# A change to a kernel

A Trainium2 kernel in raw Bass. Each change is traced through the code before it is run; then its result is given, and at the end why.

## The inputs

From the reference program:

~~~python
D_MODEL = 1024
BATCH = 1
SEQ = 256
DEPTH = 2
SGU_CHUNK = 128
SGU_GROUPS = 4
SGU_WIDTH = 512
SGU_GROUP_W = SGU_WIDTH // SGU_GROUPS
SSM_WIDTH = 512
SSM_GROUP = 16
SSM_GROUPS = SSM_WIDTH // SSM_GROUP
SSM_STATE = 64
DT_MIN = 0.001
DT_MAX = 0.1
ATT_HEADS = 8
HEAD_DIM = 64
ATT_WIDTH = ATT_HEADS * HEAD_DIM
MOBA_BLOCK = 256
MOBA_TOPK = 3
Q_CHUNK = 128
N_BRANCH = 3
IN_COLS = 2 * SGU_WIDTH + SSM_WIDTH + 3 * ATT_WIDTH + N_BRANCH * D_MODEL
D_FF = -(-8 * D_MODEL // (3 * 256)) * 256
DN_ALPHA = (2 * DEPTH) ** 0.25
DN_BETA = (8 * DEPTH) ** -0.25
LN_EPS = 1e-5
NEG_INF = -1e30
DEPTH_2 = 1
CTX_LEN = 256
GRID_W = 64
H_M = 8
D_HM = 64
W_M = H_M * D_HM
H_R = 8
D_HR = 64
W_R = H_R * D_HR
MIX_W = W_M + W_R
W_LORA = 64
A_LORA = 64
G_LORA = 128
CONV_K = 3
CONV_CH = 2 * W_M + 3 * W_R
SECTION_WIDTHS = (W_M, W_M, W_R, W_R, W_R, W_M, W_M, 4 * H_M, W_LORA, W_LORA, A_LORA, G_LORA)
IN_COLS_2 = sum(SECTION_WIDTHS)
CHUNK = 64
N_GROUPS = 4
E_PER_GROUP = 8
def setup_inputs(seed=0):
    out = dict(first_inputs(seed))
    for name, value in second_inputs(seed + 1).items():
        if name != "x":
            out[name + "_2"] = value
    return out
def setup_inputs(seed=0):
    import zlib
    import numpy as np
    out = dict(_drawn_inputs(seed))
    spreads = {}
    factors = {'sgu_ln_g': 5.478,
     'sgu_ln_b': 7.02,
     'sgu_b': 4.491,
     'ssm_lambda_re': 64.0,
     'ssm_lambda_im': 28.896,
     'ssm_log_dt': 27.24,
     'ssm_b_re': 37.44,
     'ssm_b_im': 35.856,
     'ssm_c_re': 23.56,
     'ssm_c_im': 30.296,
     'glu_b': 25.149,
     'm_bias_i_2': 3.523,
     'm_norm_w_2': 3.095,
     'r_kk_2': 35.754,
     'r_ka_2': 3.331,
     'r_norm_w_2': 3.056,
     'r_norm_b_2': 14.485,
     'ln2_b_2': 2.823,
     'rt_g_b_2': 4.578,
     'rt_e_b_2': 12.711}
    for name, (base, spread) in spreads.items():
        noise = np.random.default_rng([zlib.crc32(name.encode()), seed]).standard_normal(out[name].shape)
        drawn = base * np.exp(spread * noise) if base else spread * noise
        out[name] = jnp.asarray(drawn.astype(out[name].dtype))
    for name, factor in factors.items():
        out[name] = (out[name] * factor).astype(out[name].dtype)
    return out
~~~

## The kernel

This version passes the check below. Parts that the changes do not touch are left out, as marked.

~~~python
import math
from contextlib import ExitStack
import numpy as np
import concourse.bass as bass
from concourse import mybir
ALU = mybir.AluOpType
ACT = mybir.ActivationFunctionType
AX_X = mybir.AxisListType.X
F32 = mybir.dt.float32
P = 128
D = 1024
DC = D // P
T = 256
TT = T // P
DEPTH = 2
BANK = 512
# ... lines 17 to 21 left out
HD = 64
# ... lines 23 to 32 left out
W_IN_ORDER = [1, 2, 0, 3, 4, 5] + list(range(6, 12))
# ... lines 34 to 40 left out
    units = [("w_in", c) for c in W_IN_ORDER]
# ... lines 42 to 46 left out
    keys = [("xT", 0), ("xT", 1), ("v", 0), ("xT", 2), ("xT", 3), ("v", 1)] + [("ssm", i) for i in range(2)]
# ... lines 48 to 85 left out
        self.name, self.times, self.groups, self.units, self.closes = name, times, groups, units, closes
# ... lines 87 to 107 left out
    def __init__(self, sem, base=0, it=0, per=0):
        self.sem, self.base, self.it, self.per, self.n = sem, base, it, per, 0
    def count(self):
        self.n += 1
        return self.it * self.per + (self.base + self.n)
# ... lines 113 to 115 left out
class Kit:
# ... lines 117 to 120 left out
        ring = [ph for ph in phases if ph.name != "pairs"]
        pairs = [ph for ph in phases if ph.name == "pairs"]
        self.ring = Tickets(ring, lambda ph: ph.units, SLOTS)
# ... lines 124 to 128 left out
        sem = lambda name: ctx.enter_context(nc.semaphore(name))
# ... lines 130 to 135 left out
        self.sem = {name: sem(name) for name in events}
        self.psum = ctx.enter_context(nc.psum_tensor("psum", [P, BANKS, BANK], F32))
        self.slot = ctx.enter_context(nc.sbuf_tensor("ring", [P, SLOTS, SLOT], F32))
    def bank(self, key):
        return self.psum[:, self.banks.at[key][0], :]
    def full(self, key):
        return self.used_up(self.closes[key]) if key in self.closes else self.bank_filled[self.banks.at[key][0]]
    def full_count(self, key, it=0, ago=0):
        if key in self.closes:
            return self.ring.value(self.closes[key], it, ago)[1] + 1
        return self.fills.value(key, it, ago)[1]
    def empty(self, key):
        return self.bank_drained[self.banks.at[key][0]]
    def empty_count(self, key, it=0):
        return self.banks.value(key, it)[1]
    def drained_count(self, key, it=0, ago=0):
        return self.banks.value(key, it, ago)[1] + 1
# ... lines 153 to 156 left out
    def landed(self, key):
        return self.slot_landed[self.ring.at[key][0]]
    def landed_count(self, key, it=0):
        _, first, per = self.landings.at[key]
        return it * (per * 16) + first * 16
# ... lines 162 to 165 left out
    def count(self, name, it=0, n=None):
        unit = 16 if name.startswith("dma_") else 1
        n = self.per[name] if n is None else n
        return it * (self.per[name] * unit) + n * unit
# ... lines 170 to 178 left out
        def par(dst, src, name="dma_params"):
            sp.dma_start(dst, src).then_inc(K.sem[name], 16)
        rows = lambda a: a[one].rearrange("a (k p) n -> p (a k) n", p=P)
        src = {"glu_w": A["glu_w"], "w_a": A["w_branch_a"], "w_b": A["w_branch_b"], "w_c": A["w_branch_c"]}
# ... lines 183 to 239 left out
def layer_tensor(pe, K):
    ident = K.ident
# ... lines 242 to 244 left out
    with pe.Fori(0, DEPTH) as l:
# ... lines 246 to 266 left out
        def tokens(name, unit, tiles=range(TT)):
# ... lines 268 to 280 left out
        for tt in range(TT):
# ... lines 282 to 287 left out
        bank = K.bank(("vec", 0))
# ... lines 289 to 292 left out
        bank = K.bank(("wT", 0))
# ... lines 294 to 345 left out
        for i in range(2):
            pe.wait_ge(K.empty(("mix", i)), K.empty_count(("mix", i), l))
            bank = pairs(K.bank(("mix", i)))
            bias = K.sgu_bias[0:1, 2 * i * P:(2 * i + 2) * P].rearrange("o (j t) -> o j t", j=2)
# ... lines 350 to 431 left out
        for tt in range(TT):
# ... lines 433 to 452 left out
        for tt in range(TT):
# ... lines 454 to 480 left out
        for tt in range(TT):
# ... lines 482 to 487 left out
def layer_scalar(act, K):
    with act.Fori(0, DEPTH) as l:
# ... lines 490 to 497 left out
        for tt in range(TT):
# ... lines 499 to 529 left out
        K.link_act = Chain(K.act_done, 0, l, ACT_LINKS)
# ... lines 531 to 534 left out
        for tt in range(TT):
# ... lines 536 to 540 left out
        for n in range(HEADS):
# ... lines 542 to 544 left out
            act.activation(K.prob[:, n % 2, 0:P], K.score[:, n % 2, 0:P], ACT.Exp, bias=K.negmax[:, n % 2, 0:1],
                           scale=HD ** -0.5, accum_out=K.rowsum[:, n % 2, 0:1])
            act.activation(K.prob[:, n % 2, P:3 * P], K.score[:, n % 2, P:3 * P], ACT.Exp,
                                    bias=K.negmax[:, n % 2, 1:2], scale=HD ** -0.5,
# ... lines 549 to 571 left out
        for tt in range(TT):
# ... lines 573 to 579 left out
        for tt in range(TT):
# ... lines 581 to 584 left out
        link = Chain(K.pool_done, 0, l, POOL_LINKS)
# ... lines 586 to 624 left out
        for tt in range(TT):
# ... lines 626 to 634 left out
def layer_vector(dve, K):
    with dve.Fori(0, DEPTH) as l:
        link = Chain(K.dve_done, 0, l, 0)
        link.per = K.dve_links
        V, sv = K.vec, K.sv
        tt_op, ts_op = dve.tensor_tensor, dve.tensor_scalar
# ... lines 641 to 715 left out
        for tt in range(TT):
# ... lines 717 to 752 left out
        for tt in range(TT):
# ... lines 754 to 813 left out
        def norm(name, key, row, done):
            for tt in range(TT):
                x = K.x_tok[:, tt, :]
                for hf in range(2):
                    part = K.x_tok[:, tt, hf * BANK:(hf + 1) * BANK]
                    dve.wait_ge(K.full((key, tt, hf)), K.full_count((key, tt, hf), l))
                    dve.scalar_tensor_tensor(out=part, in0=part, scalar=DN_ALPHA, in1=K.bank((key, tt, hf)),
                                                       op0=ALU.mult, op1=ALU.add).then_inc(K.empty((key, tt, hf)), 1)
                    dve.wait_ge(K.empty((key, tt, hf)), K.drained_count((key, tt, hf), l))
                stats(x, K.x_mv[:, tt, :], K.bn, 2)
                ts_op(K.x_mv[:, tt, 1:2], K.x_mv[:, tt, 1:2], LN_EPS, None, ALU.add).then_inc(K.sem[name + "_var"], 1)
                dve.wait_ge(K.sem["dma_ln"], K.count("dma_ln", l))
                dve.scalar_tensor_tensor(out=x, in0=x, scalar=K.x_mv[:, tt, 0:1], in1=K.ln_rows[:, row, :],
                                         op0=ALU.subtract, op1=ALU.mult).then_inc(link.sem, 1)
                link.count()
                dve.wait_ge(K.sem[name + "_std"], K.count(name + "_std", l, tt + 1))
                dve.reciprocal(K.x_std[:, tt:tt + 1], K.x_std[:, tt:tt + 1]).then_inc(link.sem, 1)
                dve.wait_ge(link.sem, link.count())
                for hf in range(2):
                    part = slice(hf * BANK, (hf + 1) * BANK)
                    dve.scalar_tensor_tensor(out=x[:, part], in0=x[:, part], scalar=K.x_std[:, tt:tt + 1],
                                             in1=K.ln_rows[:, row + 1, part], op0=ALU.mult, op1=ALU.add).then_inc(K.sem[done], 1)
# ... lines 836 to 844 left out
HH = 8
# ... lines 846 to 848 left out
HP = HH // 2
ALPHA_2 = 2.0 ** 0.25
LN_EPS_2 = 1e-6
GN_EPS = 64e-5
# ... lines 853 to 858 left out
VROWS = dict(b_ada=(0, 48), m_norm_w=(48, 4), r_w0=(52, 8), r_a0=(60, 4), r_kk=(64, 4), r_ka=(68, 4), r_bonus=(72, 4),
             r_norm_w=(76, 4), r_norm_b=(80, 4), c=(84, 8), c_ctx=(92, 8))
# ... lines 861 to 864 left out
    keys = [("bvec", 0)]
# ... lines 866 to 888 left out
    keys = []
# ... lines 890 to 913 left out
    return keys
def tail_units():
# ... lines 916 to 924 stand in the diff
PLACES = 64
TOP = 2
BLOCKS = (TOP * T + EXPERTS * (PLACES - 1)) // PLACES
PAIRS = -(-BLOCKS // 2)
def pair_units():
    return [(kind, j) for j in range(2) for kind in ("pair_in", "pair_down")]
# ... lines 931 to 933 left out
    keys = [("in", 0), ("xg", 0), ("xg", 1), ("hidT", 0), ("in", 1), ("down", 0), ("hidT", 1), ("putT", 0), ("down", 1)]
    keys += [("put", tt, hf) for hf in range(2) for tt in range(TT)]
    return keys + [None] * (-len(keys) % BANKS)
def pair_closes():
    return {("in", j): ("pair_in", j) for j in range(2)} | {("down", j): ("pair_down", j) for j in range(2)}
PAIR_EVENTS = dict(weighted=1, silu=2, hid=2, out_low=2, out_high=2)
MID_EVENTS = dict(
    dma_vec=18, dma_ctx=1, dma_lora=3, silu_c=1, mod=2, nrm_var=2, nrm_std=2, nrm=2, gate_x=1, gate_ln=1, gates_ready=1,
    rk_center=4, rv_center=4, rr_center=4, mk_center=4, mq_center=4, pick=1, gate_w=1, h_m_done=1,
    conv_mk=4, conv_mq=4, kap_sq=4, ss_root=4, kh=4, bonus_in=2, cum=8,
    expo_in=16, expo=16, masked=16, weights_m=16, h_m=4, hm_sq=4, hm_var=4, hm_std=4,
    hm_c=4, zeros=1, rows_clear=1, km=1, qm=1,
)
CHUNK_EVENTS = dict(wkv_tiles=1, decay=CHUNKS * ZS, hats=CHUNKS * ZS, inv_start=CHUNKS * ZS)
TAIL_EVENTS = dict(
# ... lines 949 to 955 stand in the diff
    for c in (0, 1, 2):
        sp.wait_ge(K.used_up(("ada", c)), K.free_count(("ada", c)))
        weights = rows(A["w_ada_2"])[:, :, c * BANK:(c + 1) * BANK]
        sp.dma_start(K.slot_like(("ada", c), weights), weights).then_inc(K.landed(("ada", c)), 16)
# ... lines 960 to 985 left out
    for kind, c in mid_units()[3:]:
        if kind == "ada":
            sp.wait_ge(K.used_up((kind, c)), K.free_count((kind, c)))
            weights = rows(A["w_ada_2"])[:, :, c * BANK:(c + 1) * BANK]
            sp.dma_start(K.slot_like((kind, c), weights), weights).then_inc(K.landed((kind, c)), 16)
# ... lines 991 to 994 left out
def mid_tensor(pe, K):
    ident = K.ident
# ... lines 997 to 1005 left out
    bank = K.bank(("bvec", 0))
# ... lines 1007 to 1011 left out
    for m in range(2):
        for i in range(4):
            unit = ("ada", 6 * m + i)
# ... lines 1015 to 1047 left out
    bank = K.bank(("lw", 0))
    product(bank, [(w[:, kc, 32:160], K.hsT[:, kc, :]) for kc in range(DC)], ("lw", 0))
    pe.wait_ge(K.empty(("la", 0)), K.empty_count(("la", 0)))
    bank = K.bank(("la", 0))
    product(bank[0:64, :], [(w[:, kc, 160:224], K.hsT[:, kc, :]) for kc in range(DC)], ("la", 0))
    pe.wait_ge(K.empty(("lg", 0)), K.empty_count(("lg", 0)))
    bank = K.bank(("lg", 0))
# ... lines 1055 to 1077 left out
        bank = K.bank(("al", c))
# ... lines 1079 to 1088 left out
        bank = K.bank(("gl", i))
# ... lines 1090 to 1098 left out
        bank = K.bank(("ss", c))
# ... lines 1100 to 1105 left out
        bank = K.bank(("mv", i))
# ... lines 1107 to 1111 left out
        bank = K.bank(("bs", i))
# ... lines 1113 to 1115 left out
    bank = K.bank(("gT", 0))
    n = Z0 + HH
    for i in range(SB):
        ins = pe.transpose(bank[:, i * n:(i + 1) * n], K.g_row[0:n, i * P:(i + 1) * P], ident[0:n, 0:n])
# ... lines 1120 to 1127 left out
        bank = K.bank(("bG", h))
# ... lines 1129 to 1140 left out
        hp = h // 2
        pe.wait_ge(K.empty(("em", hp)), K.empty_count(("em", hp)))
        bank = K.bank(("em", hp))
# ... lines 1144 to 1163 left out
    head_norm_tensor(pe, K, "hm", "hv", "h_m", "hm_sq", K.mixed[:, 0:4, :])
def head_norm_tensor(pe, K, mean, var, ready, squared, src):
    for hp in range(HP):
        pe.wait_ge(K.sem[ready], K.count(ready, 0, hp + 1))
        pe.wait_ge(K.empty((mean, hp)), K.empty_count((mean, hp)))
        bank = K.bank((mean, hp))
        pe.matmul(bank[:, 0:T], K.head_mean, src[:, hp, :], start=True, stop=True).then_inc(K.full((mean, hp)), 1)
    for hp in range(HP):
        pe.wait_ge(K.sem[squared], K.count(squared, 0, hp + 1))
        pe.wait_ge(K.empty((var, hp)), K.empty_count((var, hp)))
        bank = K.bank((var, hp))
# ... lines 1175 to 1180 left out
def mid_scalar(act, K):
    link = Chain(K.act_done, K.act_base)
# ... lines 1183 to 1186 left out
    col = lambda name, i=0, n=1: K.vec2[:, VROWS[name][0] + i:VROWS[name][0] + i + n]
# ... lines 1188 to 1195 left out
    act.wait_ge(K.sem["mod"], K.count("mod", 0, 1))
    for s in range(2):
        for q in range(4):
            act.wait_ge(K.full(("hT", s, q)), K.full_count(("hT", s, q)))
            bank = K.bank(("hT", s, q))
            for j in range(2):
                kc = 2 * q + j
                ins = act.activation(K.hsT[:, kc, s * T:(s + 1) * T], bank[:, j * T:(j + 1) * T], ACT.Identity,
                                     scale=K.mod[:, 0, DC + kc, 1 - s:2 - s], bias=K.mod[:, 0, kc, 1 - s:2 - s])
# ... lines 1205 to 1212 left out
        ins = act.activation(K.row_t[r, :], K.row_t[r, :], ACT.Ln, bias=1.0)
# ... lines 1214 to 1217 left out
    def centre(name, i, base, dst, n):
        act.wait_ge(K.full((name, i)), K.full_count((name, i)))
        bank = K.bank((name, i))
# ... lines 1221 to 1223 left out
        for j in range(2):
            c = 2 * i + j
            act.activation(dst[:, c, :], bank[:, j * T:(j + 1) * T], ACT.Copy,
                                    scale=K.taps[:, 4, base + c:base + c + 1]).then_inc(K.sem[name + "_center"], 1)
# ... lines 1228 to 1272 left out
    for hp in range(HP):
# ... lines 1274 to 1277 left out
    for hp in range(HP):
# ... lines 1279 to 1281 left out
    link = Chain(K.pool_done, K.pool_base)
# ... lines 1283 to 1315 left out
    K.pool_base = link.base + link.n
def mid_vector(dve, K):
    link = Chain(K.dve_done, K.dve_base)
    tt_op, ts_op, stt = dve.tensor_tensor, dve.tensor_scalar, dve.scalar_tensor_tensor
    col = lambda name, i=0, n=1: K.vec2[:, VROWS[name][0] + i:VROWS[name][0] + i + n]
# ... lines 1321 to 1328 left out
    bank = K.bank(("bvec", 0))
# ... lines 1330 to 1334 left out
        for tt in range(TT):
# ... lines 1336 to 1341 left out
        for tt in range(TT):
# ... lines 1343 to 1348 left out
        bank = K.bank(("mod", m))
# ... lines 1350 to 1352 left out
        ts_op(K.mod[:, m, DC:], K.mod[:, m, DC:], 1.0, None, ALU.add).then_inc(K.sem["mod"], 1)
# ... lines 1354 to 1356 left out
        ins = dve.tensor_copy(K.gate_w[:, :, Z0 * k:Z0 * k + HH], w[:, :, lo:lo + HH])
    ins.then_inc(K.sem["gate_w"], 1)
    dve.wait_ge(K.full(("lif", 0)), K.full_count(("lif", 0)))
    bank = K.bank(("lif", 0))
# ... lines 1361 to 1363 left out
        ins = ts_op(K.lf_row[r, :], bank[f, :], K.bias_f[f, :], None, ALU.add)
# ... lines 1365 to 1370 left out
        stt(out=K.lf_row[r, :], in0=K.lf_row[r, :], scalar=0.0, in1=K.row_t[r, :], op0=ALU.min, op1=ALU.subtract).then_inc(link.sem, 1)
# ... lines 1372 to 1388 left out
        ins = tt_op(K.neg_m[r, :], K.neg_G[r, :], b[r, T:], ALU.subtract)
# ... lines 1390 to 1396 left out
        bank = K.bank(key)
# ... lines 1398 to 1434 left out
        stt(out=K.kmod[:, c, :], in0=K.tmp2[:, 0, :], scalar=1.0, in1=K.kmod[:, c, :], op0=ALU.add, op1=ALU.mult).then_inc(link.sem, 1)
# ... lines 1436 to 1467 left out
        stt(out=K.aT[:, c, :], in0=K.aT[:, c, :], scalar=-1.0, in1=K.kh[:, c, :], op0=ALU.mult, op1=ALU.mult).then_inc(K.sem["kh"], 1)
# ... lines 1469 to 1481 left out
        bank = K.bank(("bs", i)).rearrange("p (k n) -> p k n", k=2)
# ... lines 1483 to 1487 left out
    for h in range(HH):
        dve.wait_ge(K.full(("bG", h)), K.full_count(("bG", h)))
        bank = K.bank(("bG", h))
# ... lines 1491 to 1501 left out
        for z in range(ZS):
            dve.wait_ge(K.sem["masked"], K.count("masked", 0, 2 * h + z + 1))
            for i in range(2):
                dve.wait_ge(K.full(("qk", h, i)), K.full_count(("qk", h, i)))
                bank = K.bank(("qk", h, i)).rearrange("p (k n) -> p k n", k=2)
                part = K.st[:, h % 2, z, 2 * i:2 * i + 2, :]
# ... lines 1508 to 1516 left out
        if h % 2:
# ... lines 1518 to 1522 left out
            dve.reciprocal(K.den_abs, K.den_abs).then_inc(link.sem, 1)
            dve.wait_ge(link.sem, link.count())
            dve.wait_ge(K.full(("num", hp)), K.full_count(("num", hp)))
            tt_op(K.guard, K.den_abs, K.bank(("num", hp)), ALU.mult).then_inc(K.empty(("num", hp)), 1)
# ... lines 1527 to 1533 stand in the diff
        ins = tt_op(K.mixed[:, hp, :], K.mixed[:, hp, :], K.mixed_gate[:, hp, :], ALU.mult)
        if hp < HP - 1:
            ins.then_inc(link.sem, 1)
            dve.wait_ge(link.sem, link.count())
# ... lines 1538 to 1544 stand in the diff
        dve.wait_ge(K.empty((mean, hp)), K.drained_count((mean, hp)))
# ... lines 1546 to 1558 stand in the diff
    dve.wait_ge(link.sem, link.count())
    dve.tensor_tensor(K.hn_c[:, hp, :], K.hn_c[:, hp, :], K.hn_v[:, hp % 2, :], ALU.mult).then_inc(link.sem, 1)
    dve.wait_ge(link.sem, link.count())
# ... lines 1562 to 1566 left out
def by_pair(bank, n=P):
    return bank[:, 0:HP * n].rearrange("p (u n) -> p u n", u=HP)
def by_two(bank, n=2):
    return bank[:, 0:HP * n * CH].rearrange("p (u n t) -> p u n t", u=HP, n=n)
HEAD_ROWS = [slice(h * HD, (h + 1) * HD) for h in range(2)]
# ... lines 1572 to 1575 left out
        bank = by_pair(K.bank(key), n * CH)
# ... lines 1577 to 1692 left out
        act.activation(t.p_inv, cum, ACT.Exp, scale=DECAY_SCALE).then_inc(K.sem["decay"], 1)
# ... lines 1694 to 1718 left out
def wkv_vector(dve, K):
    tt_op, stt = dve.tensor_tensor, dve.scalar_tensor_tensor
# ... lines 1721 to 1725 left out
        before, upto = (p[:, :, 0:CH], p[:, :, 1:CH + 1]) if z == 0 else (p[:, :, 1:CH + 1], p[:, :, 0:CH])
# ... lines 1727 to 1804 left out
def wkv_tiles_gpsimd(pool, K):
    link = Chain(K.pool_done, K.pool_base)
# ... lines 1807 to 1826 left out
    pool.iota(K.rank, pattern=[[-1, EXPERTS]], base=EXPERTS, channel_multiplier=0, allow_small_or_imprecise_dtypes=True).then_inc(link.sem, 1)
    pool.wait_ge(link.sem, link.count())
    pool.wait_ge(K.sem["h_m_done"], K.count("h_m_done"))
    for t in K.wkv:
        pool.tensor_copy(t.kr[:, :, 4, :], K.one.unsqueeze(1).broadcast_to([P, HP, CH])).then_inc(link.sem, 1)
# ... lines 1832 to 1834 left out
    K.pool_base = link.base + link.n
    pool.sem_inc(K.sem["wkv_tiles"], 1)
def tail_sync(sp, K, A):
    rows = lambda a: a[0].rearrange("(k p) n -> p k n", p=P)
    for kind, c in tail_units():
        if (kind, c) == ("wo2", 0):
# ... lines 1841 to 1843 left out
            for i, a in enumerate((A["ln1_g_2"], A["ln1_b_2"], A["ln2_g_2"], A["ln2_b_2"])):
                put(K.ln2_rows[:, i, :], a.broadcast_to([P, D]))
            for i, part in enumerate((2, 5)):
                put(K.g_bias[:, i, :], A["b_ada_2"][0:1, part * D:(part + 1) * D].broadcast_to([P, D]))
            put(K.rt_w[:, :, 0:GROUPS_E], rows(A["rt_g_2"]))
            put(K.rt_w[:, :, GROUPS_E:], rows(A["rt_e_2"]))
            put(K.rt_bias[0:1, GROUPS_E:], A["rt_e_b_2"])
        src = A["w_ada_2"] if kind == "ada" else A["w_out_2"]
        sp.wait_ge(K.used_up((kind, c)), K.free_count((kind, c)))
# ... lines 1853 to 1860 stand in the diff
            bank = K.bank((name, i))
            for kc in range(DC):
                ins = pe.matmul(bank, K.c_rows[:, kc, :], w[:, kc, :], start=kc == 0, stop=kc == DC - 1)
            ins.then_inc(K.full((name, i)), 1)
# ... lines 1865 to 1906 stand in the diff
        out = K.bank(("pos", tt))[:, 0:EXPERTS]
        if tt == 1:
            pe.matmul(out, K.ones, K.chosen[:, 0, :], start=True, stop=False)
        ins = pe.matmul(out, K.earlier, K.chosen[:, tt, :], start=tt == 0, stop=True)
        if tt == 1:
            total = K.bank(("pos", tt))[:, EXPERTS:2 * EXPERTS]
# ... lines 1913 to 1934 stand in the diff
        act.activation(K.rt_s[:, tt, 1:2], K.rt_s[:, tt, 1:2], ACT.Exp).then_inc(K.sem["rt_e2"], 1)
    for tt in range(TT):
        for hf in range(2):
            act.wait_ge(K.full(("h2", tt, hf)), K.full_count(("h2", tt, hf)))
# ... lines 1939 to 1964 stand in the diff
def tail_vector(dve, K):
    link = Chain(K.dve_done, K.dve_base)
    tt_op, ts_op, stt = dve.tensor_tensor, dve.tensor_scalar, dve.scalar_tensor_tensor
    col = lambda name, i=0, n=1: K.vec2[:, VROWS[name][0] + i:VROWS[name][0] + i + n]
    for z in range(ZS):
# ... lines 1970 to 1983 stand in the diff
        dve.wait_ge(K.full(("g1", i)), K.full_count(("g1", i)))
        tt_op(K.g_rows[:, 0, part], K.bank(("g1", i)), K.g_bias[:, 0, part], ALU.add).then_inc(K.empty(("g1", i)), 1)
        dve.wait_ge(K.empty(("g1", i)), K.drained_count(("g1", i)))
    for tt in range(TT):
        for hf in range(2):
            part = slice(hf * BANK, (hf + 1) * BANK)
            x = K.x_tok[:, tt, part]
            dve.wait_ge(K.full(("out2", tt, hf)), K.full_count(("out2", tt, hf)))
            tt_op(K.tail_t, K.bank(("out2", tt, hf)), K.g_rows[:, 0, part], ALU.mult).then_inc(K.empty(("out2", tt, hf)), 1)
# ... lines 1993 to 2017 stand in the diff
    dve.wait_ge(K.full(("rt", tt)), K.full_count(("rt", tt)))
    bank = K.bank(("rt", tt))
    G, E = GROUPS_E, EXPERTS
    lg, le, t, s = K.rt_l[:, tt, 0:G], K.rt_l[:, tt, G:G + E], K.rt_t[:, tt, :], K.rt_s[:, tt, :]
    dve.tensor_copy(K.rt_l[:, tt, :], bank[:, 0:G + E]).then_inc(K.empty(("rt", tt)), 1)
    dve.wait_ge(K.empty(("rt", tt)), K.drained_count(("rt", tt)))
    def first_best(hot, values, n):
        dve.tensor_reduce(s[:, 2:3], values, AX_X, ALU.max).then_inc(link.sem, 1)
        dve.wait_ge(link.sem, link.count())
        stt(out=hot, in0=values, scalar=s[:, 2:3], in1=K.rank[:, 0:n], op0=ALU.is_equal, op1=ALU.mult).then_inc(link.sem, 1)
# ... lines 2028 to 2030 left out
        ts_op(hot, hot, s[:, 3:4], None, ALU.is_equal).then_inc(link.sem, 1)
# ... lines 2032 to 2034 left out
    ts_op(t[:, 0:G], lg, s[:, 2:3], None, ALU.subtract).then_inc(link.sem, 1)
# ... lines 2036 to 2040 left out
    ts_op(t[:, G:2 * G], hot, -1.0, BIG, ALU.add, ALU.mult).then_inc(link.sem, 1)
# ... lines 2042 to 2046 left out
    ts_op(s[:, 4:5], s[:, 2:3], 0.0, None, ALU.add).then_inc(link.sem, 1)
    dve.wait_ge(link.sem, link.count())
    stt(out=le, in0=hot1, scalar=-BIG, in1=le, op0=ALU.mult, op1=ALU.add).then_inc(link.sem, 1)
# ... lines 2050 to 2063 left out
def plan(dve, K, link):
    tt_op, ts_op, stt = dve.tensor_tensor, dve.tensor_scalar, dve.scalar_tensor_tensor
    for tt in range(TT):
        dve.wait_ge(K.full(("pos", tt)), K.full_count(("pos", tt)))
    total = K.bank(("pos", 1))[:, EXPERTS:2 * EXPERTS]
    blocks, ends, first = (K.plan[:, k, :] for k in range(3))
    ts_op(blocks, total, 0.0, None, ALU.is_gt).then_inc(link.sem, 1)
    dve.wait_ge(link.sem, link.count())
    for k in range(1, T // PLACES):
        stt(out=blocks, in0=total, scalar=float(k * PLACES), in1=blocks, op0=ALU.is_gt, op1=ALU.add).then_inc(link.sem, 1)
        dve.wait_ge(link.sem, link.count())
    dve.tensor_tensor_scan(ends, K.ones[:, 0:EXPERTS], blocks, 0.0, ALU.mult, ALU.add).then_inc(link.sem, 1)
    dve.wait_ge(link.sem, link.count())
    tt_op(first, ends, blocks, ALU.subtract).then_inc(link.sem, 1)
    dve.wait_ge(link.sem, link.count())
    ts_op(first, first, float(PLACES), None, ALU.mult).then_inc(link.sem, 1)
    dve.wait_ge(link.sem, link.count())
    n = 2 * PAIRS
    tt_op(K.ended, K.token[:, 0:n].unsqueeze(2).broadcast_to([P, n, EXPERTS]), ends.unsqueeze(1).broadcast_to([P, n, EXPERTS]),
          ALU.is_ge).then_inc(link.sem, 1)
    dve.wait_ge(link.sem, link.count())
    dve.tensor_reduce(K.owner, K.ended, AX_X, ALU.add).then_inc(link.sem, 1)
    dve.wait_ge(link.sem, link.count())
    ts_op(K.owner, K.owner, float(EXPERTS - 1), None, ALU.min).then_inc(link.sem, 1)
    dve.wait_ge(link.sem, link.count())
    dve.tensor_copy(K.block_expert[:, 0:n], K.owner)
    dve.tensor_copy(K.block_expert[:, n:n + 1], ends[:, EXPERTS - 1:EXPERTS]).then_inc(K.sem["planned"], 1)
    for tt in range(TT):
        t = K.plan[:, 3, :]
        tt_op(K.chosen[:, tt, :], K.bank(("pos", tt))[:, 0:EXPERTS], first, ALU.add).then_inc(K.empty(("pos", tt)), 1)
        dve.wait_ge(K.empty(("pos", tt)), K.drained_count(("pos", tt)))
        for k in range(TOP):
            tt_op(t, K.chosen[:, tt, :], K.rt_hot[:, tt, 1 + k, :], ALU.mult).then_inc(link.sem, 1)
            dve.wait_ge(link.sem, link.count())
            dve.tensor_reduce(K.place[:, tt, k:k + 1], t, AX_X, ALU.add).then_inc(link.sem, 1)
            dve.wait_ge(link.sem, link.count())
def pair_sync(sp, K, A):
    sp.wait_ge(K.sem["planned"], K.count("planned"))
    blocks = block_count(sp, K)
    with sp.Fori(0, PAIRS) as i, sp.If(i * 2 < blocks):
        for j in range(2):
            e = sp.value_load(K.block_expert[0:1, bass.ds(i * 2 + j, 1)], min_val=0, max_val=EXPERTS - 1)
# ... lines 2106 to 2111 stand in the diff
                    sp.dma_start(dst.rearrange("p (k n) -> p k n", k=k), weights).then_inc(K.landed((unit, j)), 16)
def block_count(eng, K):
    eng.wait_ge(K.sem["planned"], K.count("planned"))
    return eng.value_load(K.block_expert[0:1, 2 * PAIRS:2 * PAIRS + 1], min_val=1, max_val=BLOCKS)
def pair_tensor(pe, K):
    for tt in range(TT):
        for hf in range(2):
            pe.wait_ge(K.empty(("h2", tt, hf)), K.drained_count(("h2", tt, hf)))
    blocks = block_count(pe, K)
    def gather(q, bank):
        for u in range(4):
            kc = 4 * q + u
            for tt in range(TT):
                ins = pe.matmul(bank[:, u * P:(u + 1) * P], K.x_hat[:, tt, kc * P:(kc + 1) * P], K.chosen_at[:, tt, :],
# ... lines 2126 to 2131 left out
    with pe.Fori(0, PAIRS) as i, pe.If(i * 2 < blocks):
        def in_products(j):
            mine = slice(j * PLACES, (j + 1) * PLACES)
            pe.wait_ge(K.landed(("pair_in", j)), K.landed_count(("pair_in", j), i))
# ... lines 2136 to 2175 left out
        for tt in range(TT):
# ... lines 2177 to 2180 left out
        for hf, name in enumerate(("out_low", "out_high")):
# ... lines 2182 to 2217 left out
    for tt in range(TT):
        ins = dve.tensor_scalar(K.hit[:, tt, 0, :], slots, K.place[:, tt, 0:1], None, ALU.is_equal)
    ins.then_inc(link.sem, 1)
    dve.wait_ge(link.sem, link.count())
    for tt in range(TT):
        ins = dve.scalar_tensor_tensor(out=K.chosen_at[:, tt, :], in0=slots, scalar=K.place[:, tt, 1:2], in1=K.hit[:, tt, 0, :],
                                       op0=ALU.is_equal, op1=ALU.add)
# ... lines 2225 to 2227 left out
    for tt in range(TT):
# ... lines 2229 to 2233 left out
    for tt in range(TT):
        ins = dve.tensor_tensor(K.weight_at[:, tt, :], K.hit[:, tt, 1, :], K.hit[:, tt, 2, :], ALU.add)
    ins.then_inc(K.sem["weighted"], 1)
PLACE_LINKS, FIRST_LINKS = 4, 2
def pair_vector(dve, K):
    blocks = block_count(dve, K)
    link = Chain(K.place_done)
# ... lines 2241 to 2245 left out
    with dve.Fori(0, PAIRS) as i, dve.If(i * 2 < blocks):
# ... lines 2247 to 2265 left out
        dve.tensor_scalar(K.place, K.place, 2.0 * PLACES, None, ALU.subtract).then_inc(link.sem, 1)
        dve.wait_ge(link.sem, link.count())
        choose(dve, K, link, 2 * PLACES)
        for hf in range(2):
            for tt in range(TT):
                key = ("put", tt, hf)
                part = K.acc[:, tt, hf * BANK:(hf + 1) * BANK]
                dve.wait_ge(K.full(key), K.full_count(key, i))
                dve.tensor_tensor(part, part, K.bank(key), ALU.add).then_inc(K.empty(key), 1)
                dve.wait_ge(K.empty(key), K.drained_count(key, i))
        dve.sem_inc(link.sem, 1)
        link.count()
# ... lines 2278 to 2290 stand in the diff
        act.activation(K.x_std2[:, tt:tt + 1], K.x_mv2[:, tt, 1:2], ACT.Sqrt).then_inc(K.sem["x5_std"], 1)
NAMES = ["x", "w_in", "sgu_ln_g", "sgu_ln_b", "sgu_w", "sgu_b", "ssm_lambda_re", "ssm_lambda_im", "ssm_log_dt",
# ... lines 2293 to 2443 left out
def constants(pool, K):
# ... lines 2445 to 2459 left out
    for lo, n, base in ((0, P, 0), (P, T, -P)):
        part = K.distance[:, lo:lo + n]
        pool.iota(part, pattern=[[1, n]], base=base, channel_multiplier=-1, allow_small_or_imprecise_dtypes=True).then_inc(link.sem, 1)
# ... lines 2463 to 2468 left out
def program(nc, A, out):
# ... lines 2470 to 2475 left out
    with ExitStack() as ctx:
# ... lines 2477 to 2486 left out
        K.ident, K.token, K.distance, K.ones, K.half_pi = tile(P), tile(T), tile(3 * P), tile(P), tile(1)
# ... lines 2488 to 2493 left out
        def _(sp):
            for tt, landed in enumerate((K.dma_x, K.dma_x_2)):
                sp.dma_start(K.x_tok[:, tt, :], A["x"][0, tt * P:(tt + 1) * P, :]).then_inc(landed, 16)
            layer_sync(sp, K, A)
# ... lines 2498 to 2506 stand in the diff
            layer_gpsimd(pool, K)
            mid_gpsimd(pool, K)
# ... lines 2509 to 2526 left out
        def _(dve):
            for landed in (K.dma_x, K.dma_x_2):
                dve.wait_ge(landed, 16)
# ... lines 2530 to 2551 left out
~~~

## The check

Each version is built for the chip and then run in the instruction-level simulator with its race detector on. The run must end, and the outputs must be finite and agree with the reference within bounds. A version can fail by a data race, a semaphore race, a deadlock, NaN or inf, wrong values, a read of memory that it has not written, or a refusal by the build. The simulator fills memory that was never written with NaN and refuses most reads of bytes that still belong to an earlier tile. The race detector takes semaphore waits and drains, with what follows from them, as order. Queue order serves between TensorE's matmuls and transposes, except in the row-tile case below; on another engine it does not order a compute instruction's write after an earlier compute instruction's read, whatever the distance. It also counts as data races, when nothing orders them, two engines on one PSUM bank and 32-partition quadrant, reads included; two matmuls from different row tiles of one tiling mode into one bank and quadrant; and two Pool instructions in which different Q7 cores both read or both write the same 16 partitions, the cores being counted from each operand's start partition. A wait on an engine's compute instruction covers its earlier compute instructions. Most reads of SBUF or PSUM bytes last written under another tensor's name are refused, padding included.

## Change 1, to the kernel above

~~~diff
--- before.py
+++ after.py
@@ -916,9 +916,10 @@
     return [("ada", 4), ("ada", 5), ("wo2", 0), ("wo2", 1), ("ada", 10), ("ada", 11)]
 def tail_groups():
     keys = [(k, hp) for k in ("ym", "yv") for hp in range(HP)] + [("g1", i) for i in range(2)]
-    keys += [("out2", tt, hf) for hf in range(2) for tt in range(TT)] + [("h2T", q) for q in range(4)]
-    keys += [("rt", tt) for tt in range(TT)] + [("h2", tt, hf) for tt in range(TT) for hf in range(2)]
-    return keys + [("g2", i) for i in range(2)] + [("pos", tt) for tt in range(TT)]
+    keys += [("out2", tt, hf) for tt in range(TT) for hf in range(2)]
+    for tt in range(TT):
+        keys += [("h2T", 2 * tt), ("h2T", 2 * tt + 1), ("rt", tt)]
+    return keys + [("g2", 0)] + [("pos", tt) for tt in range(TT)] + [("h2", tt, hf) for tt in range(TT) for hf in range(2)] + [("g2", 1)]
 def tail_closes():
     return {("g1", i): ("ada", 4 + i) for i in range(2)} | {("g2", i): ("ada", 10 + i) for i in range(2)} | {
         ("out2", 1, i): ("wo2", i) for i in range(2)}
@@ -949,7 +950,7 @@
     y_ready=4, y_c=4, y_sq=4, y_var=4, y_std=4, mixed_r=4, c_rows=1, dma_tail=9,
     x3_var=2, x3_std=2, x3=2, x4_var=2, x4_std=2, x4=2, rt_exp=2, rt_e2=2, route=2, acc_zero=1,
     planned=1, chosen_at=1,
-    x5_var=2, x5_std=2, x5=1,
+    x5_var=2, x5_std=2, x5=2,
 )
 def mid_sync(sp, K, A):
     rows = lambda a: a[0].rearrange("(k p) n -> p k n", p=P)
@@ -1527,7 +1528,8 @@
             dve.wait_ge(K.empty(("num", hp)), K.drained_count(("num", hp)))
             tt_op(K.mixed[:, hp, :], K.guard[:, 0:T], K.guard[:, T:], ALU.add).then_inc(K.sem["h_m"], 1)
             dve.wait_ge(K.sem["h_m"], K.count("h_m", 0, hp + 1))
-    head_norm_vector(dve, K, link, "hm", "hv", "hm_c", "hm_var", "hm_std", K.mixed[:, 0:4, :], LN_EPS_2)
+    head_norm_vector(dve, K, link, "hm", "hv", "hm_c", "hm_var", K.mixed[:, 0:4, :], LN_EPS_2,
+                     lambda hp: norm(dve, K, link, hp, "hm_std"))
     for hp in range(HP):
         ts_op(K.mixed[:, hp, :], K.hn_c[:, hp, :], col("m_norm_w", hp), None, ALU.mult).then_inc(link.sem, 1)
         dve.wait_ge(link.sem, link.count())
@@ -1538,7 +1540,7 @@
         else:
             ins.then_inc(K.sem["h_m_done"], 1)
     K.dve_base = link.base + link.n
-def head_norm_vector(dve, K, link, mean, var, centred, v, std, src, eps):
+def head_norm_vector(dve, K, link, mean, var, centred, v, src, eps, normed):
     for hp in range(HP):
         dve.wait_ge(K.full((mean, hp)), K.full_count((mean, hp)))
         dve.tensor_tensor(K.hn_c[:, hp, :], src[:, hp, :], K.bank((mean, hp))[:, 0:T], ALU.subtract).then_inc(K.empty((mean, hp)), 1)
@@ -1546,13 +1548,13 @@
         dve.sem_inc(K.sem[centred], 1)
     for hp in range(HP):
         if hp >= 2:
-            norm(dve, K, link, hp - 2, std)
+            normed(hp - 2)
         dve.wait_ge(K.full((var, hp)), K.full_count((var, hp)))
         dve.tensor_scalar(K.hn_v[:, hp % 2, :], K.bank((var, hp))[:, 0:T], eps, None, ALU.add).then_inc(K.empty((var, hp)), 1)
         dve.wait_ge(K.empty((var, hp)), K.drained_count((var, hp)))
         dve.sem_inc(K.sem[v], 1)
     for hp in range(HP - 2, HP):
-        norm(dve, K, link, hp, std)
+        normed(hp)
 def norm(dve, K, link, hp, std):
     dve.wait_ge(K.sem[std], K.count(std, 0, hp + 1))
     dve.reciprocal(K.hn_v[:, hp % 2, :], K.hn_v[:, hp % 2, :]).then_inc(link.sem, 1)
@@ -1853,8 +1855,9 @@
         weights = rows(src)[:, :, c * BANK:(c + 1) * BANK]
         sp.dma_start(K.slot_like((kind, c), weights), weights).then_inc(K.landed((kind, c)), 16)
 def tail_tensor(pe, K):
-    def gate_rows(name, units):
-        for i, u in enumerate(units):
+    def gate_rows(name, units, halves=(0, 1)):
+        for i in halves:
+            u = units[i]
             pe.wait_ge(K.landed(("ada", u)), K.landed_count(("ada", u)))
             w = K.weights(("ada", u), DC, BANK)
             pe.wait_ge(K.empty((name, i)), K.empty_count((name, i)))
@@ -1865,42 +1868,48 @@
     head_norm_tensor(pe, K, "ym", "yv", "y_ready", "y_sq", K.y_sum)
     pe.wait_ge(K.sem["c_rows"], K.count("c_rows"))
     gate_rows("g1", (4, 5))
-    pe.wait_ge(K.sem["mixed_r"], K.count("mixed_r"))
-    for hf in range(2):
-        pe.wait_ge(K.landed(("wo2", hf)), K.landed_count(("wo2", hf)))
+    def out_product(tt, hf, kcs):
         w = K.weights(("wo2", hf), DC, BANK)
-        for tt in range(TT):
-            pe.wait_ge(K.empty(("out2", tt, hf)), K.empty_count(("out2", tt, hf)))
-            bank = K.bank(("out2", tt, hf))
-            for kc in range(DC):
-                ins = pe.matmul(bank, K.mixed[:, kc, tt * P:(tt + 1) * P], w[:, kc, :], start=kc == 0, stop=kc == DC - 1)
-            ins.then_inc(K.full(("out2", tt, hf)), 1)
-    for q in range(4):
-        pe.wait_ge(K.empty(("h2T", q)), K.empty_count(("h2T", q)))
-        bank = K.bank(("h2T", q)).rearrange("p (k n) -> p k n", k=2)
-        for j in range(2):
-            for tt in range(TT):
-                pe.wait_ge(K.sem["x4"], K.count("x4", 0, tt + 1))
-                ins = pe.transpose(bank[:, j, tt * P:(tt + 1) * P], K.x_hat[:, tt, (2 * q + j) * P:(2 * q + j + 1) * P], K.ident)
-        ins.then_inc(K.full(("h2T", q)), 1)
-    for q in range(4):
-        pe.wait_ge(K.empty(("h2T", q)), K.drained_count(("h2T", q)))
-    pe.wait_ge(K.sem["dma_tail"], K.count("dma_tail"))
-    for tt in range(TT):
+        bank = K.bank(("out2", tt, hf))
+        for kc in kcs:
+            if kc >= DC // 2:
+                pe.wait_ge(K.sem["mixed_r"], K.count("mixed_r", 0, kc - DC // 2 + 1))
+            ins = pe.matmul(bank, K.mixed[:, kc, tt * P:(tt + 1) * P], w[:, kc, :], start=kc == 0, stop=kc == DC - 1)
+        return ins
+    def token_tile_turned(tt):
+        pe.wait_ge(K.sem["x4"], K.count("x4", 0, tt + 1))
+        for i in range(2):
+            pe.wait_ge(K.empty(("h2T", 2 * tt + i)), K.empty_count(("h2T", 2 * tt + i)))
+            bank = K.bank(("h2T", 2 * tt + i)).rearrange("p (k n) -> p k n", k=4)
+            for c in range(4):
+                ins = pe.transpose(bank[:, c, :], K.x_hat[:, tt, (4 * i + c) * P:(4 * i + c + 1) * P], K.ident)
+            ins.then_inc(K.full(("h2T", 2 * tt + i)), 1)
+    def router_products(tt):
         pe.wait_ge(K.empty(("rt", tt)), K.empty_count(("rt", tt)))
         bank = K.bank(("rt", tt))
         out = bank[:, 0:GROUPS_E + EXPERTS]
+        pe.matmul(out, K.ones[0:1, :], K.rt_bias[0:1, :], start=True, stop=False)
         for kc in range(DC):
-            pe.matmul(out, K.h2T[:, kc, tt * P:(tt + 1) * P], K.rt_w[:, kc, :], start=kc == 0, stop=False)
-        pe.matmul(out, K.ones[0:1, :], K.rt_bias[0:1, :], start=False, stop=True).then_inc(K.full(("rt", tt)), 1)
+            if kc % 4 == 0:
+                q = 2 * tt + kc // 4
+                pe.wait_ge(K.empty(("h2T", q)), K.drained_count(("h2T", q)))
+            ins = pe.matmul(out, K.h2T[:, kc, tt * P:(tt + 1) * P], K.rt_w[:, kc, :], start=False, stop=kc == DC - 1)
+        ins.then_inc(K.full(("rt", tt)), 1)
+    for hf in range(2):
+        pe.wait_ge(K.landed(("wo2", hf)), K.landed_count(("wo2", hf)))
     for tt in range(TT):
         for hf in range(2):
-            pe.wait_ge(K.empty(("h2", tt, hf)), K.empty_count(("h2", tt, hf)))
-            bank = K.bank(("h2", tt, hf))
-            for j in range(4):
-                ins = pe.transpose(bank[:, j * P:(j + 1) * P], K.h2T[:, 4 * hf + j, tt * P:(tt + 1) * P], K.ident)
-            ins.then_inc(K.full(("h2", tt, hf)), 1)
-    gate_rows("g2", (10, 11))
+            pe.wait_ge(K.empty(("out2", tt, hf)), K.empty_count(("out2", tt, hf)))
+            if tt == 0:
+                out_product(tt, hf, range(DC // 2))
+        for hf in range(2):
+            ins = out_product(tt, hf, range(DC // 2 if tt == 0 else 0, DC))
+            ins.then_inc(K.full(("out2", tt, hf)), 1)
+    pe.wait_ge(K.sem["dma_tail"], K.count("dma_tail"))
+    for tt in range(TT):
+        token_tile_turned(tt)
+        router_products(tt)
+    gate_rows("g2", (10, 11), (0,))
     pe.wait_ge(K.sem["route"], K.count("route"))
     for tt in range(TT):
         pe.wait_ge(K.empty(("pos", tt)), K.empty_count(("pos", tt)))
@@ -1913,22 +1922,30 @@
             pe.matmul(total, K.ones, K.chosen[:, 0, :], start=True, stop=False)
             ins = pe.matmul(total, K.ones, K.chosen[:, 1, :], start=False, stop=True)
         ins.then_inc(K.full(("pos", tt)), 1)
+    for tt in range(TT):
+        for hf in range(2):
+            pe.wait_ge(K.empty(("h2", tt, hf)), K.empty_count(("h2", tt, hf)))
+            bank = K.bank(("h2", tt, hf))
+            for j in range(4):
+                ins = pe.transpose(bank[:, j * P:(j + 1) * P], K.h2T[:, 4 * hf + j, tt * P:(tt + 1) * P], K.ident)
+            ins.then_inc(K.full(("h2", tt, hf)), 1)
+    gate_rows("g2", (10, 11), (1,))
 def tail_scalar(act, K):
     head_norm_scalar(act, K, ("yv",), "y_sq", "y_var", "y_std", "y_c")
     for tt in range(TT):
         act.wait_ge(K.sem["x3_var"], K.count("x3_var", 0, tt + 1))
         act.activation(K.x_std2[:, tt:tt + 1], K.x_mv2[:, tt, 1:2], ACT.Sqrt).then_inc(K.sem["x3_std"], 1)
-    for tt in range(TT):
         act.wait_ge(K.sem["x4_var"], K.count("x4_var", 0, tt + 1))
         act.activation(K.x_std2[:, tt:tt + 1], K.x_mv2[:, tt, 1:2], ACT.Sqrt).then_inc(K.sem["x4_std"], 1)
-    for q in range(4):
-        act.wait_ge(K.full(("h2T", q)), K.full_count(("h2T", q)))
-        bank = K.bank(("h2T", q))
-        for j in range(2):
-            kc = 2 * q + j
-            ins = act.activation(K.h2T[:, kc, :], bank[:, j * T:(j + 1) * T], ACT.Identity,
-                                 scale=K.mod[:, 1, DC + kc, 0:1], bias=K.mod[:, 1, kc, 0:1])
-        ins.then_inc(K.empty(("h2T", q)), 1)
+        for i in range(2):
+            q = 2 * tt + i
+            act.wait_ge(K.full(("h2T", q)), K.full_count(("h2T", q)))
+            bank = K.bank(("h2T", q)).rearrange("p (k n) -> p k n", k=4)
+            for c in range(4):
+                kc = 4 * i + c
+                ins = act.activation(K.h2T[:, kc, tt * P:(tt + 1) * P], bank[:, c, :], ACT.Identity,
+                                     scale=K.mod[:, 1, DC + kc, 0:1], bias=K.mod[:, 1, kc, 0:1])
+            ins.then_inc(K.empty(("h2T", q)), 1)
     for tt in range(TT):
         act.wait_ge(K.sem["rt_exp"], K.count("rt_exp", 0, tt + 1))
         act.activation(K.rt_t[:, tt, 0:GROUPS_E], K.rt_t[:, tt, 0:GROUPS_E], ACT.Exp, accum_out=K.rt_s[:, tt, 0:1])
@@ -1939,26 +1956,22 @@
             half = K.x_hat[:, tt, :].rearrange("t (k p) -> t p k", k=DC)[:, hf * (P // 2):(hf + 1) * (P // 2), :]
             bank = K.bank(("h2", tt, hf)).rearrange("t (p k) -> t p k", k=DC)
             act.activation(half, bank, ACT.Copy).then_inc(K.empty(("h2", tt, hf)), 1)
-def layer_norm_2(dve, K, link, name, row, signal_last):
-    for tt in range(TT):
-        dve.wait_ge(K.sem[name + "_std"], K.count(name + "_std", 0, tt + 1))
-        x = K.x_tok[:, tt, :]
-        dve.reciprocal(K.x_std2[:, tt:tt + 1], K.x_std2[:, tt:tt + 1]).then_inc(link.sem, 1)
-        dve.wait_ge(link.sem, link.count())
-        dve.tensor_scalar(x, x, K.x_mv2[:, tt, 0:1], K.x_std2[:, tt:tt + 1], ALU.subtract, ALU.mult).then_inc(link.sem, 1)
-        dve.wait_ge(link.sem, link.count())
-        dve.tensor_tensor(x, x, K.ln2_rows[:, row, :], ALU.mult).then_inc(link.sem, 1)
-        dve.wait_ge(link.sem, link.count())
-        ins = dve.tensor_tensor(x, x, K.ln2_rows[:, row + 1, :], ALU.add)
-        if not signal_last or tt < TT - 1:
-            ins.then_inc(link.sem, 1)
-            dve.wait_ge(link.sem, link.count())
-        else:
-            ins.then_inc(K.sem[signal_last], 1)
+def layer_norm_2(dve, K, link, name, row, tt):
+    dve.wait_ge(K.sem[name + "_std"], K.count(name + "_std", 0, tt + 1))
+    x = K.x_tok[:, tt, :]
+    dve.reciprocal(K.x_std2[:, tt:tt + 1], K.x_std2[:, tt:tt + 1]).then_inc(link.sem, 1)
+    dve.wait_ge(link.sem, link.count())
+    dve.scalar_tensor_tensor(out=x, in0=x, scalar=K.x_mv2[:, tt, 0:1], in1=K.ln2_rows[:, row, :],
+                             op0=ALU.subtract, op1=ALU.mult).then_inc(link.sem, 1)
+    dve.wait_ge(link.sem, link.count())
+    return dve.scalar_tensor_tensor(out=x, in0=x, scalar=K.x_std2[:, tt:tt + 1], in1=K.ln2_rows[:, row + 1, :],
+                                    op0=ALU.mult, op1=ALU.add)
 def row_stats(dve, K, link, x, tt, name):
     for i in range(2):
         dve.bn_stats(K.bn3[:, i, :], x[:, i * BANK:(i + 1) * BANK]).then_inc(link.sem, 1)
         dve.wait_ge(link.sem, link.count())
+    row_variance(dve, K, link, tt, name)
+def row_variance(dve, K, link, tt, name):
     dve.bn_aggr(K.x_mv2[:, tt, :], K.bn3.rearrange("p a b -> p (a b)")).then_inc(link.sem, 1)
     dve.wait_ge(link.sem, link.count())
     dve.tensor_scalar(K.x_mv2[:, tt, 1:2], K.x_mv2[:, tt, 1:2], LN_EPS_2, None, ALU.add).then_inc(K.sem[name], 1)
@@ -1970,14 +1983,18 @@
         dve.wait_ge(K.empty(("y", CHUNKS - 1, z)), K.drained_count(("y", CHUNKS - 1, z)))
     dve.sem_inc(K.sem["y_ready"], 4)
     dve.tensor_copy(K.c_rows, K.c_col[:, :, 0:1].broadcast_to([P, DC, P])).then_inc(K.sem["c_rows"], 1)
-    head_norm_vector(dve, K, link, "ym", "yv", "y_c", "y_var", "y_std", K.y_sum, GN_EPS)
-    for hp in range(HP):
+    def normed(hp):
         out = K.mixed[:, 4 + hp, :]
-        ts_op(out, K.hn_c[:, hp, :], col("r_norm_w", hp), col("r_norm_b", hp), ALU.mult, ALU.add).then_inc(link.sem, 1)
-        dve.wait_ge(link.sem, link.count())
-        tt_op(out, out, K.bonus[:, hp, :], ALU.add).then_inc(link.sem, 1)
+        dve.wait_ge(K.sem["y_std"], K.count("y_std", 0, hp + 1))
+        rstd = K.hn_v[:, hp % 2, :]
+        dve.reciprocal(rstd, rstd).then_inc(link.sem, 1)
+        dve.wait_ge(link.sem, link.count())
+        stt(out=out, in0=K.hn_c[:, hp, :], scalar=col("r_norm_w", hp), in1=rstd, op0=ALU.mult, op1=ALU.mult).then_inc(link.sem, 1)
+        dve.wait_ge(link.sem, link.count())
+        stt(out=out, in0=out, scalar=col("r_norm_b", hp), in1=K.bonus[:, hp, :], op0=ALU.add, op1=ALU.add).then_inc(link.sem, 1)
         dve.wait_ge(link.sem, link.count())
         tt_op(out, out, K.g_T[:, hp, :], ALU.mult).then_inc(K.sem["mixed_r"], 1)
+    head_norm_vector(dve, K, link, "ym", "yv", "y_c", "y_var", K.y_sum, GN_EPS, normed)
     dve.wait_ge(K.sem["dma_tail"], K.count("dma_tail"))
     for i in range(2):
         part = slice(i * BANK, (i + 1) * BANK)
@@ -1993,25 +2010,26 @@
             dve.wait_ge(K.empty(("out2", tt, hf)), K.drained_count(("out2", tt, hf)))
             stt(out=x, in0=x, scalar=ALPHA_2, in1=K.tail_t, op0=ALU.mult, op1=ALU.add).then_inc(link.sem, 1)
             dve.wait_ge(link.sem, link.count())
-        row_stats(dve, K, link, K.x_tok[:, tt, :], tt, "x3_var")
-    layer_norm_2(dve, K, link, "x3", 0, None)
-    for tt in range(TT):
+            dve.bn_stats(K.bn3[:, hf, :], x).then_inc(link.sem, 1)
+            dve.wait_ge(link.sem, link.count())
+        row_variance(dve, K, link, tt, "x3_var")
+        layer_norm_2(dve, K, link, "x3", 0, tt).then_inc(link.sem, 1)
+        dve.wait_ge(link.sem, link.count())
         row_stats(dve, K, link, K.x_tok[:, tt, :], tt, "x4_var")
-    for tt in range(TT):
         dve.wait_ge(K.sem["x4_std"], K.count("x4_std", 0, tt + 1))
         dve.reciprocal(K.x_std2[:, tt:tt + 1], K.x_std2[:, tt:tt + 1]).then_inc(link.sem, 1)
         dve.wait_ge(link.sem, link.count())
         ts_op(K.x_hat[:, tt, :], K.x_tok[:, tt, :], K.x_mv2[:, tt, 0:1], K.x_std2[:, tt:tt + 1], ALU.subtract, ALU.mult).then_inc(K.sem["x4"], 1)
+    dve.memset(K.acc, 0.0).then_inc(K.sem["acc_zero"], 1)
+    dve.wait_ge(K.sem["acc_zero"], K.count("acc_zero"))
     for tt in range(TT):
         route(dve, K, link, tt)
+    plan(dve, K, link)
     for i in range(2):
         part = slice(i * BANK, (i + 1) * BANK)
         dve.wait_ge(K.full(("g2", i)), K.full_count(("g2", i)))
         tt_op(K.g_rows[:, 1, part], K.bank(("g2", i)), K.g_bias[:, 1, part], ALU.add).then_inc(K.empty(("g2", i)), 1)
         dve.wait_ge(K.empty(("g2", i)), K.drained_count(("g2", i)))
-    plan(dve, K, link)
-    dve.memset(K.acc, 0.0).then_inc(K.sem["acc_zero"], 1)
-    dve.wait_ge(K.sem["acc_zero"], K.count("acc_zero"))
     K.dve_base = link.base + link.n
 def route(dve, K, link, tt):
     tt_op, ts_op, stt = dve.tensor_tensor, dve.tensor_scalar, dve.scalar_tensor_tensor
@@ -2106,6 +2124,8 @@
             for unit, sources in (("pair_in", (A["ex_gate_2"], A["ex_up_2"])), ("pair_down", (A["ex_down_2"],))):
                 sp.wait_ge(K.used_up((unit, j)), K.free_count((unit, j), i))
                 sp.sem_inc(K.sync_steps, 1)
+                if (unit, j) == ("pair_down", 0):
+                    sp.wait_ge(K.full(("g2", 1)), K.full_count(("g2", 1)))
                 for a, dst in zip(sources, K.pair_w[unit, j]):
                     k = a.shape[2] // P
                     weights = a[0, bass.ds(e, 1)].rearrange("a (p k) n -> p (a k) n", k=k)
@@ -2278,13 +2298,17 @@
 def finish_vector(dve, K):
     link = Chain(K.dve_done, K.dve_base)
     for tt in range(TT):
-        dve.tensor_tensor(K.acc[:, tt, :], K.acc[:, tt, :], K.g_rows[:, 1, :], ALU.mult).then_inc(link.sem, 1)
-        dve.wait_ge(link.sem, link.count())
-        x = K.x_tok[:, tt, :]
-        dve.scalar_tensor_tensor(out=x, in0=x, scalar=ALPHA_2, in1=K.acc[:, tt, :], op0=ALU.mult, op1=ALU.add).then_inc(link.sem, 1)
-        dve.wait_ge(link.sem, link.count())
-        row_stats(dve, K, link, x, tt, "x5_var")
-    layer_norm_2(dve, K, link, "x5", 2, "x5")
+        for hf in range(2):
+            part = slice(hf * BANK, (hf + 1) * BANK)
+            x, acc = K.x_tok[:, tt, part], K.acc[:, tt, part]
+            dve.tensor_tensor(acc, acc, K.g_rows[:, 1, part], ALU.mult).then_inc(link.sem, 1)
+            dve.wait_ge(link.sem, link.count())
+            dve.scalar_tensor_tensor(out=x, in0=x, scalar=ALPHA_2, in1=acc, op0=ALU.mult, op1=ALU.add).then_inc(link.sem, 1)
+            dve.wait_ge(link.sem, link.count())
+            dve.bn_stats(K.bn3[:, hf, :], x).then_inc(link.sem, 1)
+            dve.wait_ge(link.sem, link.count())
+        row_variance(dve, K, link, tt, "x5_var")
+        layer_norm_2(dve, K, link, "x5", 2, tt).then_inc(K.sem["x5"], 1)
 def finish_scalar(act, K):
     for tt in range(TT):
         act.wait_ge(K.sem["x5_var"], K.count("x5_var", 0, tt + 1))
@@ -2498,9 +2522,10 @@
             mid_sync(sp, K, A)
             tail_sync(sp, K, A)
             pair_sync(sp, K, A)
-            sp.wait_ge(K.sem["x5"], K.count("x5"))
-            sp.dma_start(out[0].rearrange("(a p) d -> p a d", p=P), K.x_tok).then_inc(K.dma_out, 16)
-            sp.wait_ge(K.dma_out, 16)
+            for tt in range(TT):
+                sp.wait_ge(K.sem["x5"], K.count("x5", 0, tt + 1))
+                sp.dma_start(out[0, tt * P:(tt + 1) * P, :], K.x_tok[:, tt, :]).then_inc(K.dma_out, 16)
+            sp.wait_ge(K.dma_out, 32)
         @block.gpsimd
         def _(pool):
             constants(pool, K)
~~~

### Trace

1. Hunks in order.
- `tail_groups`: new order of the same 28 bank tickets. Out2 goes tt-major, h2T and rt alternate, and g2 is split around pos and h2.
- `x5=2`: event total.
- `head_norm_vector`: takes a `normed` callback. `mid_vector` passes `norm` with `hm_std`.
- `tail_tensor`: `gate_rows` gets `halves`; out products are split by kc; h2T is one token tile by four chunks; the router bias goes first; h2 moves after pos.
- `tail_scalar`: x3, x4 and h2T work per tt.
- `layer_norm_2` handles one tt in two fused operations; `row_variance` is split out.
- `tail_vector`: fused `normed`, per-tt norm chain, early `acc` memset, `plan` before the g2 drain.
- `pair_sync`: extra wait on g2 half 1.
- `finish_vector` and output: halves, and one DMA per tt.

2. Bank tickets. Take ym at bank b and eight banks. ym is b..b+3 and yv b+4..b+7. g1 is b, b+1. Out2 (0,0),(0,1),(1,0),(1,1) is b+2..b+5. h2T0 and h2T1 are b+6, b+7; rt0 is b; h2T2 and h2T3 are b+1, b+2; rt1 is b+3. g2,0 is b+4; pos0 and pos1 are b+5, b+6; the four h2 are b+7, b, b+1, b+2; g2,1 is b+3. The total was 8+2+4+4+2+4+2+2 = 28 and is 8+2+4+6+1+2+4+1 = 28. Does PE fill in ticket order? The code order is ym, yv, g1, out2 0, out2 1, turned/rt 0, turned/rt 1, g2,0, pos, h2, g2,1: the same order. Each fill has a wait on `K.empty`, so two engines in one bank are separated, as the Trainium skill's PSUM page demands.

3. Does an empty wait form a cycle? rt0 needs g1,0 drained, which DVE does before the out2 loop. h2T3 and rt1 need out2 (0,*) drained by DVE at tt=0. pos1 needs h2T0 drained by ACT. h2 (0,1) needs rt0 drained and g2,1 needs rt1 drained, both at the start of `route`. PE waits for `route` before pos, so these are past. DVE in `plan` needs only pos. Then DVE waits g2,0 and g2,1, which PE produces without needing DVE again. No cycle.

4. Chain through one token tile. DVE tt=0: out2 halves, `x3_var`; ACT increments `x3_std` to 1; DVE normalises, increments `x4_var`; ACT `x4_std`; DVE writes x_hat and `x4` to 1. PE has finished out2 for tt=1 and waits `x4` 1; it turns h2T0 and h2T1, ACT copies, PE waits the drains inside `router_products(0)`. Then ACT takes x3 for tt=1. From PE, DVE tt=1 needs only out2 (1,*), already issued. ACT reaches `rt_exp` after h2T3, which needs `x4` 2, incremented before DVE enters `route`. It runs to the end.

5. Head norm. Is `hn_v[:, hp % 2]` overwritten early? At hp=2 `normed(0)` runs first; it waits `y_std` 1, its reciprocal is waited, and the first stt that reads `rstd` is waited through `link.count()` before hp=2 writes. The last two are hp 2 and 3. Three link increments meet three counts. Arithmetic: hn_c * w * rstd, then + norm_b + bonus, then * g_T, equal to the old chain. The last multiply increments `mixed_r` once per hp, four in all, matching `mixed_r=4`. `mid_vector` keeps the same `norm` call.

6. Writing `K.mixed[:, 4 + hp, :]` earlier: PE reads it at kc = 4+hp after `mixed_r` count kc-3, so kc=4 waits 1 and kc=7 waits 4. kc 0..3 for tt=0 now read before any `mixed_r` wait. Who orders them after the `mid_vector` writes? PE waited `c_rows`, incremented by a DVE copy that stands after the last write of `mixed[:, 0:4]` with `h_m_done`; a wait on an engine's compute instruction covers its earlier compute instructions. Closed.

7. Interleaved out2 groups: (0,0) kc 0..3, (0,1) kc 0..3, then 4..7 of each. `start` is at kc=0 only and the banks are b+2 and b+3. The PSUM page says the clearing of bits covers one bank, so neither partial sum is lost. For tt=1 the range is 0..8. wo2 hf is last read at (1,hf), which is the key in `tail_closes`. Both wo2 units must now be resident together; consecutive ring tickets give that for any ring of two or more slots, though the slot count is left out.

8. Router. Bias `start=True` writes all 128 output partitions and all GROUPS_E+EXPERTS columns; the eight chunks accumulate with `start=False`, stop at kc=7. `dma_tail` is waited before it. The h2T view with k=4 is 4 x 128 = 512 columns, one bank. ACT maps kc = 4i+c, the transposes use chunk 4i+c, and scale and bias use kc. The drained waits take q = 2tt and 2tt+1. Correct. The h2 transposes read `h2T` after all four drains.

9. x_hat. ACT overwrites x_hat from the h2 banks after h2 full; PE had transposed x_hat in `token_tile_turned` before, on the same queue, so the wait covers those reads. The pair gather still waits all h2 drains.

10. Norm arithmetic and small buffers. (x-mean)*g, then *rstd + b is the old value. x_std2 of one tt: the x3 use ends in a waited stt before `x4_var`, so ACT's second sqrt is ordered after the read. x_mv2 is rewritten after `x3_std` was waited, which covers ACT's read. `bn3` is rewritten after the waited `bn_aggr`. The unwaited x_hat write of tt=0 reads only tt=0 columns, and tt=1 touches others. The out2 half: `tail_t` is read by a waited stt before the next write. Link counts match in `row_variance`, the loop and `finish_vector`.

11. `acc` memset is now before `route`. Its one visible reader and writer is DVE, with an `acc_zero` wait. Does its memory overlay a live tile such as c_rows or h2T? The allocation lines are left out; the printed lines show no overlay.

12. `plan` before g2. `planned` now precedes the PE read of ada 11. SP starts pair_in 0 after `planned`; that follows pos full, and PE's g2,0 came before pos, so wo2 and ada 10 are read out. ada 11 is guarded by `sp.wait_ge(K.full(("g2", 1)), ...)` before pair_down 0, and pair_in 1 and pair_down 1 follow on SP. Does pair_in 0 share bytes with ada 11's slot? The placing of `pair_w` is left out, so this cannot be tested. The wait is on a fixed value that a PE increment already reached on later trips; PE needs no pair weight to make it, so there is no deadlock. c_rows for g2,1 is not written by `plan` in the printed lines.

13. DVE pair work starts after g2,1 is drained, and `g_rows[:, 1, :]` is read in `finish_vector` after those waits. Its halves cover 0..511 and 512..1023.

14. Output. `x5` is raised to 1 and 2; SP waits tt+1 and sends x_tok[:, tt, :], while DVE at tt=1 writes other columns. Both DMAs raise `dma_out`, and the only wait is for the full 32. The DMA page warns against intermediate values on a shared semaphore, and none is waited for. Closed.

15. Weighing. No fault follows from the printed lines. The riskiest access is a pair weight DMA while ada 11 is still to be read; the line that closes it from pair_down 0 on is the new g2,1 wait, with pair_in 0's placement unseen. The early `acc` memset ranks second. The forecast is a pass.

Verdict before the run: it passes the check (chance of passing: 80 in 100).

### Result

The version passed the check. It also gave the right result on a Trainium2 chip.

## Why change 1 passed

A near version failed with a data race:

~~~text
RaceCondition: Single-core race (core 0)
WRITE(ring) without proper synchronization with prior op READ(ring) which is PE instruction #6603, but this WRITE is only synchronized with PE instructions through #6586. The current op is SDMA packets on HWDGE queue of SP (qSPDynamicHW) engines 0,1,2,3,4,5,6,7,8,9,10,11,12,13,14,15 (#215 on engine 0).
Prior Instruction I-9012 :  PE Matmult wait:S[bank3_drained]>=89 out=[dt.float32@psum_set+1536:[[4096, 128], [1, 512]]] in=[dt.float32@ring_set+8192:[[12288, 128], [1, 512]], dt.float32@arena_set+26275:[[40856, 128], [1, 128]]] start_tensor_calc=True stop_tensor_calc=False tile_size=(128, 128) tile_position=(0, 0) 
[cut]
~~~

From that version to this one:

~~~diff
--- before.py
+++ after.py
@@ -2125,4 +2125,6 @@
                 sp.wait_ge(K.used_up((unit, j)), K.free_count((unit, j), i))
                 sp.sem_inc(K.sync_steps, 1)
+                if (unit, j) == ("pair_down", 0):
+                    sp.wait_ge(K.full(("g2", 1)), K.full_count(("g2", 1)))
                 for a, dst in zip(sources, K.pair_w[unit, j]):
                     k = a.shape[2] // P
~~~

The riskiest move is `plan` ahead of the `g2` drain, with `gate_rows("g2", (10, 11), (1,))` left last on PE. `planned` now reaches SP before PE has read the `("ada", 11)` weights, so it no longer protects them. The lines that do are `if (unit, j) == ("pair_down", 0):` and `sp.wait_ge(K.full(("g2", 1)), K.full_count(("g2", 1)))`. `full` of a closing key is `used_up` of its ring unit, so that wait covers PE's reads of ada 11.

The near version lacks exactly those two lines. Its message names an SP DMA writing `ring`, ordered only through PE #6586, against PE #6603. That reader has `start_tensor_calc=True`, an arena stationary operand, and output at 1536 = 3 × 512, bank 3. The ticket order puts `("g2", 1)` there if the phase starts at bank 0. From #6586 to #6603 is 17: sixteen h2 transposes, then the first g2,1 matmul. So #6586 fits the last `pos` matmul, which is all that `planned` covers. The writer is the first `pair_down` load or a later one, since the added wait stands before that load and SP issues the rest behind it.

The deciding rule is the check's: semaphore waits order accesses. The DMA page agrees that a DMA's ordering comes from a semaphore waited on by the issuing engine.

The trace in hindsight. The forecast was right. Step 12 decided it: it found that `planned` now precedes the ada 11 read and named the added wait. 

Steps 7, 11 and 12 leaned on left-out lines. For step 7, the message's ring row of 12288 against `DC` × `BANK` = 4096 gives three slots, enough for both wo2 units. For step 12, the pass settles that `pair_in` 0 does not race with the ada 11 read. For step 11, it settles that the early `acc` memset overwrites nothing still in use.

To carry over. When planning or a signal is moved ahead of work that still reads a shared weight ring, check that each later DMA onto the bytes still to be read waits for the last delayed read, since the old signal no longer covers it.
